# A change to a kernel

A Trainium2 kernel in raw Bass. Each change is traced through the code before it is run; then its result is given, and at the end why.

## The inputs

From the reference program:

~~~python
D_MODEL = 2048
BATCH = 1
SEQ = 256
DEPTH = 1
MEM_LEN = 256
N_BRANCH = 4
MIX_WIDTH = D_MODEL // 4
NSA_HEAD_DIM = 64
NSA_HEADS = MIX_WIDTH // NSA_HEAD_DIM
NSA_KV_GROUPS = 2
NSA_GQA = NSA_HEADS // NSA_KV_GROUPS
NSA_N_BRANCH = 3
NSA_CMP_LEN = 32
NSA_CMP_STRIDE = 16
NSA_SEL_BLOCK = 64
NSA_N_SEL = 16
NSA_WINDOW = 512
NSA_Q_BLOCK = 128
NSA_FORCE_SCORE = 1e6
HGRN_HEAD_DIM = 128
HGRN_HEADS = MIX_WIDTH // HGRN_HEAD_DIM
HGRN_CHUNK = 64
HGRN_F_MIN = 1e-6
POOL_WINDOWS = (2, 4, 8, 16)
POOL_GROUPS = 4
POOL_GROUP_DIM = MIX_WIDTH // POOL_GROUPS
SG_CHUNK = 128
SG_HEADS = 4
SG_HEAD_DIM = MIX_WIDTH // SG_HEADS
X_HEADS = 4
X_HEAD_DIM = 128
X_WIDTH = X_HEADS * X_HEAD_DIM
D_FF = 5632
CONV_WIDTH = 3
LN_EPS = 1e-5
NEG_INF = -1e30
DEEPNORM_ALPHA = (2 * DEPTH) ** 0.25
DEEPNORM_BETA = (8 * DEPTH) ** -0.25
W_IN_COLS = sum(IN_SPLITS)
N_MEM = 256
MLSTM_WIDTH = D_MODEL // 2
MLSTM_HEADS = 4
MLSTM_HEAD_DIM = MLSTM_WIDTH // MLSTM_HEADS
MLSTM_CHUNK = 64
def setup_inputs(seed=0):
    out = dict(first_inputs(seed))
    for name, value in second_inputs(seed + 1).items():
        if name != "x":
            out[name + "_2"] = value
    return out
def setup_inputs(seed=0):
    import zlib
    import numpy as np
    out = dict(_drawn_inputs(seed))
    spreads = {}
    factors = {'nsa_cmp_pos': 2.89,
     'hgrn_norm_g': 6.471,
     'pool_scale': 4.862,
     'sg_ln_g': 8.0,
     'sg_ln_b': 8.0,
     'sg_b': 5.568,
     'mem_ln_g': 8.0,
     'mem_ln_b': 7.231,
     'ffn_conv_b': 8.0,
     'conv_b_2': 8.0,
     'mh_g_2': 8.0,
     'rel_bias_2': 3.138}
    for name, (base, spread) in spreads.items():
        noise = np.random.default_rng([zlib.crc32(name.encode()), seed]).standard_normal(out[name].shape)
        drawn = base * np.exp(spread * noise) if base else spread * noise
        out[name] = jnp.asarray(drawn.astype(out[name].dtype))
    for name, factor in factors.items():
        out[name] = (out[name] * factor).astype(out[name].dtype)
    return out
~~~

## The kernel

This version passes the check below. Parts that the changes do not touch are left out, as marked.

~~~python
import itertools
from contextlib import ExitStack, contextmanager
import numpy as np
import concourse.bass as bass
from concourse import mybir
F32 = mybir.dt.float32
F32R = mybir.dt.float32r
ALU = mybir.AluOpType
ACT = mybir.ActivationFunctionType
AX = mybir.AxisListType.X
P = 128
T = 256
NT = T // P
D = 2048
DC = D // P
CB = 4
UNIT = CB * P
SLOTS = 4
NB = D // UNIT
# ... lines 20 to 22 left out
ALPHA = 2.0 ** 0.25
# ... lines 24 to 40 left out
UNITS = _n
# ... lines 42 to 63 left out
def shape_tables():
# ... lines 65 to 67 left out
    ident = np.eye(P)
    tri = (p <= np.arange(P)[None, :]) * 1.0
    ones = np.ones((P, P))
    core = np.concatenate([ident, tri, ones], 1)
# ... lines 72 to 83 left out
    mult = ((dist >= 0) & (dist <= 128)) * 1.0 + ((dist >= 0) & (dist % 4 == 0)) + ((dist >= 0) & (dist % 16 == 0))
# ... lines 85 to 93 left out
    at, n = {}, 0
    for k, v in parts.items():
        at[k] = (n, n + v.shape[1])
        n += v.shape[1]
    return at, np.concatenate(list(parts.values()), 1).astype(np.float32)
class Walk:
    def __init__(self):
        self.n, self.off = {}, {}
    def at(self, key, k=1):
        self.n[key] = self.n.get(key, 0) + k
        return self.n[key] + self.off.get(key, 0)
    def now(self, key):
        return self.n.get(key, 0) + self.off.get(key, 0)
# ... lines 107 to 116 left out
class Shadow:
    def __init__(self, first, end, blocks):
        self.first, self.end, self.blocks = BASE[first], BASE[end], blocks
        self.ends = list(itertools.accumulate(UNITS_OF[kind] for kind, _ in blocks))
# ... lines 121 to 126 left out
    def place(self, unit):
        n = self.complete(unit)
        return n, unit - self.first - (self.ends[n] - UNITS_OF[self.blocks[n][0]])
def narrow_blocks(tile):
    return [("N", tile[:, 0:2, :]), ("N", tile[:, 2:4, :])]
def two_blocks(nc, a, tables, out):
    tab_at, _ = shape_tables()
    ctx = ExitStack()
    with ctx:
        def place(name, at, shape, dt=F32):
            n = int(np.prod(shape[1:])) * 4
            assert at + n <= 229344, (name, at + n)
            return nc.alloc_sbuf_tensor_at(name, shape, dt, offset=at)
        def sem(name):
            return ctx.enter_context(nc.semaphore(name))
        KB = 1024
        W0 = 16512
        wraw = place("wraw", W0, [P, SLOTS, CB, UNIT])
        whi = place("whi", W0 + 32 * KB, [P, SLOTS, CB, UNIT], F32R)
        wlo = place("wlo", W0 + 64 * KB, [P, SLOTS, CB, UNIT], F32R)
        A0 = W0 + 96 * KB
# ... lines 148 to 152 left out
        alt_h, alt_l = alt_hl[:, 0], alt_hl[:, 1]
        hid = place("hid", X0, [P, FC, T])
        Y1 = X0 + 32 * KB
        Z0 = Y1 + 28 * KB + 512
        res = place("res", Z0, [P, DC, T])
        tok = place("tok", Z0, [P, NB, NT, UNIT])
        C0 = Z0 + 16 * KB
# ... lines 160 to 165 stand in the diff
        GAIN_AT = {"memory": (Z0, Z0 + 8 * KB), "x1": (Y1 + 12 * KB, Y1 + 20 * KB), "x2": (X0 + 4 * KB, X0 + 20 * KB),
                   "x3": (X0, X0 + 8 * KB), "x4": (Y1 + 12 * KB, Y1 + 20 * KB), "x5": (Y1 + 12 * KB, Y1 + 20 * KB),
                   "y": (X0, X0 + 8 * KB)}
        gain_t = {k: place(f"gain_{k}", at[0], [P, D]) for k, at in GAIN_AT.items()}
        bias_t = {k: place(f"bias_{k}", at[1], [P, D]) for k, at in GAIN_AT.items()}
        n_q = place("n_q", Y1, [P, 4, T])
        n_kv = place("n_kv", Y1 + 4 * KB, [P, 4, T])
# ... lines 173 to 183 left out
        st = place("st", Y1 + 28 * KB, [P, 76])
        bst = place("bst", C0 + 6 * P * 4, [P, NT, NB * 6])
        mv = place("mv", C0 + 6 * P * 4 + 192, [P, NT, 2])
        rstd = place("rstd", C0 + 6 * P * 4 + 224, [P, NT])
# ... lines 188 to 220 left out
        x_s = [place(f"x_s{t}", at, [P, 4, T]) for t, at in enumerate((Y1 + 12 * KB, Y1 + 20 * KB))]
# ... lines 222 to 225 left out
        d_in = [[place(f"d{x}{g}", at + 4 * j * KB, [P, 4, T] if x != "v" else [P, NT, MIX]) for j, x in enumerate("qkv")]
# ... lines 227 to 231 left out
        f_h = [place(f"f_h{j}", at, [P, CB, T], F32R) for j, at in ((0, Y1 + 12 * KB), (1, A0))]
        f_l = [place(f"f_l{j}", at, [P, CB, T], F32R) for j, at in ((0, Y1 + 24 * KB), (1, A0 + 4 * KB))]
# ... lines 234 to 236 left out
        l_in = [[place(f"l{x}{g}", at + 4 * j * KB, [P, 4, T] if x in "qk" else [P, NT, MIX]) for j, x in enumerate("qkvo")]
# ... lines 238 to 253 left out
        b_vec = [place(f"b_vec{n}", X0 + 16 * KB if n == 0 else Y1 + 24 * KB, [P, heads, SKEW])
                 for n, (_, heads) in enumerate(BIAS_HEADS)]
        b_hot = place("b_hot", Y1 + 22 * KB, [REL, SKEW])
        b_rel = place("b_rel", Y1 + 23 * KB + 512, [REL, 8])
        ps = ctx.enter_context(nc.psum_tensor("ps", [P, 8 * 512], F32))
# ... lines 259 to 273 left out
        lo_done = sem("lo_done")
        unit_done = sem("unit_done")
# ... lines 276 to 285 left out
        dve_step = sem("dve_step")
        tokens_again = [sem(f"tokens_again{q}") for q in range(NB)]
        gains_in = sem("gains_in")
# ... lines 289 to 306 left out
        silu_used = sem("silu_used")
        gate_used = sem("gate_used")
        hidden_ready = sem("hidden_ready")
        bias_made = sem("bias_made")
        bias_saved = sem("bias_saved")
        bias_out = sem("bias_out")
        sums_read = sem("sums_read")
# ... lines 314 to 319 stand in the diff
        def after(name):
            return OPERANDS.index(name) + 1
        APART = ("x1", "x2", "x5")
        def pieces(name, n=None):
            sizes = [8 if x in APART else 4 for x in WHOLE]
            at = WHOLE.index(name)
            return sum(sizes[:at]) + (sizes[at] if n is None else n)
# ... lines 327 to 346 left out
        def rows(w, r0, c0, cols=UNIT):
            return w[r0:r0 + UNIT, c0:c0 + cols].rearrange("(k p) n -> p k n", p=P)
# ... lines 349 to 354 left out
        def gains_loaded(name):
            return 32 * (NORMS.index(name) + 1)
# ... lines 357 to 363 left out
        block = ctx.enter_context(nc.Block())
        @block.sync
        def _(sp):
            w = Walk()
            def load(src, cols=UNIT, chunks=CB):
                g = w.at("unit")
                slot = (w.n["unit"] - 1) % SLOTS
                if w.n["unit"] > SLOTS:
                    sp.wait_ge(lo_done, g - SLOTS)
                sp.dma_start(wraw[:, slot, 0:chunks, 0:cols], src).then_inc(loaded[slot], 16)
            def column(mat, c0, cols=UNIT, k=D, r0=0):
                for u in range(k // UNIT):
                    load(rows(mat, r0 + u * UNIT, c0, cols), cols)
            def narrow_unit(src):
                g = w.at("unit")
                slot = (w.n["unit"] - 1) % SLOTS
                sp.wait_ge(lo_done, g - SLOTS)
                sp.dma_start(narrow(wraw[:, slot]), src.rearrange("(k p) n -> p k n", p=P)).then_inc(loaded[slot], 16)
            def narrow_column(mat, c0):
                for half in range(2):
                    for u in range(2):
                        narrow_unit(mat[u * 2 * UNIT:(u + 1) * 2 * UNIT, c0 + half * T:c0 + half * T + T])
            def tokens(dst, src, landed, which=range(NB)):
                for q in which:
                    sp.dma_start(dst[:, q], src.rearrange("(n p) d -> p n d", p=P)[:, :, q * UNIT:(q + 1) * UNIT]
                                 ).then_inc(landed[q], 16)
            def features(dst, src, landed, which=range(NB)):
                for q in which:
                    sp.dma_start(dst[:, CB * q:CB * q + CB, :], src[:, CB * q:CB * q + CB, :]).then_inc(landed[q], 16)
            features(res, a["x_features"], tokens_in, (0,))
            w.at("unit")
            for h in range(2):
                sp.dma_start(wraw[:, 0, 2 * h:2 * h + 2, :], rows(win, 0, C_Q)[:, 2 * h:2 * h + 2, :]).then_inc(first_half[h], 16)
# ... lines 397 to 416 left out
            def square(mat):
                with sp.Fori(0, NB // 2) as i, w.loop(i, 0, NB // 2, {"unit": 8}):
# ... lines 419 to 422 left out
            def ffn(gate, gate_c, up, up_c, down):
                with sp.Fori(0, FB) as i, w.loop(i, 0, FB, {"unit": 8}):
                    for mat, c0 in ((gate, gate_c), (up, up_c)):
                        for u in range(4):
                            load(mat[u * UNIT:(u + 1) * UNIT, bass.ds(i * UNIT + c0, UNIT)]
                                 .rearrange("(k p) n -> p k n", p=P))
                with sp.Fori(0, FB) as i, w.loop(i, 0, FB, {"unit": 4}):
# ... lines 430 to 432 left out
            sp.wait_ge(unit_done, BASE["merge"])
# ... lines 434 to 439 left out
            for g in range(2):
                for c0 in (0, 1024, 2048, 3072):
                    (narrow_column if g and c0 < 2048 else column)(win2, c0 + g * UNIT)
                    if g + c0 == 0:
                        load(a["gates_2"], DC * GATE_COLS, 1)
            for g in range(2):
                for c0 in (0, 1024, 2048):
                    (narrow_column if c0 < 2048 else column)(win2, C2_DQ + c0 + g * UNIT)
# ... lines 448 to 452 left out
            sp.wait_ge(piece_ready, pieces("mixed2"))
# ... lines 454 to 458 left out
            with sp.Fori(1, 4) as i, w.loop(i, 1, 3, {"unit": 12}):
# ... lines 460 to 466 left out
                            r = u % 2 * 2 * UNIT
                            narrow_unit(mat[r:r + 2 * UNIT, bass.ds(i * UNIT + u // 2 * T, T)])
            for units in ((0, 1, 2), (3,)):
                for cb in range(2):
                    for u in units:
                        load(rows(a["xo_2"][0], u * UNIT, cb * UNIT))
            column(a["xo_2"][0], 2 * UNIT)
# ... lines 474 to 483 stand in the diff
            w = Walk()
            def hi(n):
                for _ in range(n):
                    g = w.at("unit")
                    slot = (w.n["unit"] - 1) % SLOTS
                    act.wait_ge(loaded[slot], w.at(f"slot{slot}", 16))
                    if w.n["unit"] > SLOTS:
                        act.wait_ge(unit_done, g - SLOTS)
                    k, c = part_of(w.n["unit"] - 1)
                    act.activation(whi[:, slot, k, c], wraw[:, slot, k, c], ACT.Copy).then_inc(hi_done, 1)
            def hi_first():
                w.at("unit")
                for half in range(2):
                    act.wait_ge(first_half[half], 16)
                    c = slice(2 * half, 2 * half + 2)
                    for h in range(2):
                        x = act.activation(paired(whi[:, 0, c])[:, :, :, h, :], apart(wraw[:, 0, c])[:, :, h, :, :], ACT.Copy)
                    x.then_inc(hi_done if half else first_high, 1)
            def hi_by_pairs(n):
                for _ in range(n):
                    slot = w.at("unit") - 1
                    act.wait_ge(loaded[slot], w.at(f"slot{slot}", 16))
                    for h in range(2):
                        x = act.activation(paired(whi[:, slot])[:, :, :, h, :], apart(wraw[:, slot])[:, :, h, :, :], ACT.Copy)
# ... lines 508 to 510 left out
            def mapping(*ins):
                act.wait_ge(shifted, w.at("shifted"))
                for n, (dst, src, fn) in enumerate(ins):
                    x = act.activation(dst, src, fn)
                    if n == len(ins) - 1:
                        x.then_inc(mapped, 1)
# ... lines 517 to 519 left out
            def gains_for(name):
                act.dma_start(gain_t[name][:, :], norm_w[name][0].partition_broadcast(P)).then_inc(gains_in, 16)
                act.dma_start(bias_t[name][:, :], norm_w[name][1].partition_broadcast(P)).then_inc(gains_in, 16)
# ... lines 523 to 526 left out
            def high_of(dst, src, q, landed):
                act.wait_ge(tokens_in[q], landed)
                c = slice(CB * q, CB * q + CB)
# ... lines 530 to 532 left out
            def deviation():
                mapping((rstd[:, :], rstd[:, :], ACT.Sqrt))
# ... lines 535 to 540 left out
            def tile_deviation(h):
                mapping((rstd[:, h:h + 1], rstd[:, h:h + 1], ACT.Sqrt))
# ... lines 543 to 567 left out
            def save_gates():
# ... lines 569 to 571 left out
                act.wait_ge(unit_done, BASE["gates"] + CB * (n + 1))
# ... lines 573 to 671 left out
            def ffn(ahead, following):
                per = {"unit": 8, "silu": 1, **{f"slot{s}": 32 for s in range(4)}}
                def save_half(dst, bank, done):
                    act.wait_ge(unit_done, done)
# ... lines 676 to 703 left out
            act.wait_ge(unit_done, BASE["xq"])
            gains_for("x2")
            hi(3)
            act.wait_ge(unit_done, BASE["xq"] + 4)
# ... lines 708 to 736 left out
            act.dma_start(kept_dram.ap(), tok[:, :, :, :]).then_inc(kept_out, 16)
# ... lines 738 to 740 left out
            mapping((l_e[:, :, :], l_e[:, :, :], ACT.Exp))
            mapping((l_e[:, :, :], l_e[:, :, :], ACT.Ln))
            at_unit[0] = behind_lstm.first
            for g in range(2):
# ... lines 745 to 749 left out
                q, k, _, o = l_in[g]
                fill(behind_lstm, LSTM_FILL[g][0])
                if g == 0:
                    mapping((q[:, :, :], l_a[:, :, :], ACT.Silu))
                mapping((k[:, :, :], l_a[:, :, :], ACT.Silu))
                mapping((o[:, :, :], o[:, :, :], ACT.Sigmoid))
# ... lines 756 to 758 left out
                for qt in range(NT):
                    n = P * (qt + 1)
                    fill(behind_lstm, LSTM_FILL[g][1 + 2 * qt])
                    mapping((l_s[:, :, 0:n], l_s[:, :, 0:n], ACT.Exp), (st[:, 8:10], st[:, 8:10], ACT.Exp))
# ... lines 763 to 765 left out
                    mapping((st[:, 32:34], st[:, 32:34], ACT.Sqrt))
                hi(2)
                if g == 0:
                    mapping((l_in[1][0][:, :, :], l_a[:, :, :], ACT.Silu))
            for g in range(2):
                act.wait_ge(operand, after(f"ml1" if g == 0 else "di0"))
                if g == 0:
                    small(d_tab[:, :, :], tab("dil").rearrange("p (a n) -> p a n", a=2))
                    act.wait_ge(kept_out, 16)
                    act.dma_start(tok[:, :, :, :], kept_dram.ap()).then_inc(kept_in, 16)
# ... lines 776 to 781 left out
                for qt in range(NT):
# ... lines 783 to 787 left out
                    mapping((d_s[:, :, 0:n], d_s[:, :, 0:n], ACT.Exp))
# ... lines 789 to 800 left out
            for head in range(4):
                hi(4)
                mapping((x2_s[:, :, :], x2_s[:, :, :], ACT.Exp))
                hi(3 if head < 3 else 2)
                save_turned(x2_pt[:, :], ps[:, PT_:PT_ + 512])
                if head < 3:
                    hi(5)
            act.wait_ge(piece_ready, pieces("xb"))
            gains_for("x5")
# ... lines 810 to 817 stand in the diff
            w = Walk()
            def products(parts, units, hi, lo, bank, chunk=0, fresh=True, last=True, first_of=None,
                         begin=0, turning=None):
                for u in range(begin, units):
                    if turning:
                        name, plan = turning
                        for q in plan[u]:
# ... lines 825 to 828 left out
                    slot = (w.n["unit"] - 1) % SLOTS
                    if w.n["unit"] == 1:
                        pe.wait_ge(first_low, 1)
                    else:
                        pe.wait_ge(lo_done, n)
                    for k in range(CB):
                        if w.n["unit"] == 1 and k == 2:
                            pe.wait_ge(lo_done, n)
                        begun = set()
                        for kind, c, width, h, at in parts:
                            first = fresh and u == 0 and k == 0 and at // 512 not in begun
                            begun.add(at // 512)
                            stop = last and u == units - 1 and k == CB - 1
                            kc = chunk + u * CB + k
                            for n, (wt, op) in enumerate(((whi, hi), (whi, lo), (wlo, hi))):
                                wk = wt[:, slot, k, c:c + width]
# ... lines 845 to 854 left out
                    ins.then_inc(unit_done, 1)
            def double(bank, units, hi, first_of=None, turning=None):
                for u in range(units):
# ... lines 858 to 864 left out
                    slot = (w.n["unit"] - 1) % SLOTS
                    for k in range(CB):
                        for s in range(CB):
                            mm(ps[:, bank + s * UNIT:bank + s * UNIT + 2 * T], whi[:, slot, k, s * P:s * P + P],
                               hi[:, CB * u + k, :, :], u + k == 0, False)
                    pe.wait_ge(lo_done, n)
                    for k in range(CB):
                        for s in range(CB):
                            x = mm(ps[:, bank + s * UNIT:bank + s * UNIT + T], wlo[:, slot, k, s * P:s * P + P],
                                   hi[:, CB * u + k, 0, :], False, u + 1 == units and k + 1 == CB)
                    x.then_inc(unit_done, 1)
            def narrow_products(units, hi, bank, first_of=None, begin=0):
                for u in range(begin, units):
                    pe.wait_ge(lo_done, w.at("unit"))
                    slot = (w.n["unit"] - 1) % SLOTS
                    wh, wl = narrow(whi[:, slot]), narrow(wlo[:, slot])
                    for k in range(2 * CB):
# ... lines 882 to 884 left out
                        for s in range(2):
                            o, c = bank + s * UNIT, slice(s * P, s * P + P)
                            mm(ps[:, o:o + UNIT], wh[:, k, c], both_halves(hi)[:, kc], kc == 0, False)
                            x = mm(ps[:, o:o + T], wl[:, k, c], hi[:, kc, :], False, kc == DC - 1)
                    x.then_inc(unit_done, 1)
            def narrow_column(hi=act_h, first_of=None):
                for half in range(2):
                    b = w.at("block")
                    pe.wait_ge(block_saved, b - 2)
                    narrow_products(2, hi, ((w.n["block"] - 1) % 2) * 1024, first_of if half == 0 else None)
            def column(parts=F_BLOCK, units=4, hi=act_h, lo=act_l, first_of=None, chunk=0, last=True, turning=None):
                b = w.at("block")
# ... lines 897 to 902 left out
            def gate_columns():
# ... lines 904 to 906 left out
                pe.wait_ge(lo_done, w.at("unit"))
                slot = (w.n["unit"] - 1) % SLOTS
# ... lines 909 to 912 left out
                ins.then_inc(unit_done, 1)
# ... lines 914 to 928 left out
            def saved():
                pe.wait_ge(block_saved, w.now("block"))
            def mm(o, left, right, start, stop):
                return pe.matmul(o, left, right, start=start, stop=stop, skip_group_check=True)
# ... lines 933 to 955 left out
            def tile_unit(unit, h, hi, lo, bank, chunk, first, last):
                slot = (unit - 1) % SLOTS
# ... lines 958 to 966 left out
            def turn_probs(s, heads, keys):
                if w.n.get("turned", 0):
                    pe.wait_ge(turned_saved, w.now("turned"))
# ... lines 970 to 976 left out
            def probs_kept():
                pe.wait_ge(turned_saved, w.now("turned"))
# ... lines 979 to 983 left out
            def make_bias(n, bank):
                first, heads = BIAS_HEADS[n]
                pe.wait_ge(small_in, 16 * SMALL["bias"])
# ... lines 987 to 996 left out
            pe.wait_ge(block_saved, w.now("block") - 2)
# ... lines 998 to 1098 left out
            def last_column(name, hi, lo):
                w.at("block")
                products(T_BLOCK, 1, hi, lo, PC, last=False)
                first = w.now("unit") + 1
                for u in range(3):
                    pe.wait_ge(lo_done, first + u)
                    x = tile_unit(first + u, 0, hi, lo, PC, CB * (u + 1), False, u == 2)
                x.then_inc(tile_done, 1)
                for u in range(3):
# ... lines 1108 to 1110 left out
                    tile_unit(w.at("unit"), 1, hi, lo, PC, CB * (u + 1), False, u == 2).then_inc(unit_done, 1)
# ... lines 1112 to 1115 left out
            def gate_apart(name):
                base = w.now("unit")
                both = [ps[:, s * UNIT:(s + 1) * UNIT].rearrange("p (x t) -> p x t", x=2) for s in range(CB)]
                for u in range(4):
# ... lines 1120 to 1123 left out
                    slot = (base + u) % SLOTS
                    for k in range(CB):
                        for s in range(CB):
                            mm(both[s][:, :, 0:P], whi[:, slot, k, s * P:s * P + P], act_hl[:, CB * u + k, :, 0:P],
                               u + k == 0, False)
                for u in range(4):
# ... lines 1130 to 1132 left out
                    pe.wait_ge(lo_done, w.at("unit"))
                    slot = (base + u) % SLOTS
                    for k in range(CB):
                        for s in range(CB):
                            mm(both[s][:, :, P:T], whi[:, slot, k, s * P:s * P + P], act_hl[:, CB * u + k, :, P:T], False, False)
                            x = mm(both[s][:, 0, :], wlo[:, slot, k, s * P:s * P + P], act_hl[:, CB * u + k, 0, :], False,
                                   u + k == 2 * CB - 2)
                    x.then_inc(unit_done, 1)
            def ffn(first_of, by_tiles=False):
                def gate_up(first=False):
                    pe.wait_ge(conv_done, w.now("conv") + 1)
# ... lines 1144 to 1154 left out
                def piece(fresh, last, parity):
                    pe.wait_ge(hidden_ready, w.at("hidden"))
                    for cb in range(NB):
                        if fresh and cb == 0:
                            pe.wait_ge(conv_done, w.now("conv") + 1)
                        elif fresh and cb == 2:
                            pe.wait_ge(silu_used, w.at("used"))
                        products(T_BLOCK, 1, f_h[parity], f_l[parity], cb * 1024, fresh=fresh, last=last)
# ... lines 1163 to 1166 left out
                piece(False, False, 1)
                if not by_tiles:
                    piece(False, True, 0)
                    return
                pe.wait_ge(hidden_ready, w.at("hidden"))
                for h in range(NT):
                    for cb in range(NB):
# ... lines 1174 to 1184 stand in the diff
            w.at("block")
            gate_apart("x1")
            saved()
            pe.wait_ge(kv_in, 32)
            scores = (PC, 0)
            answers = (PO, 0)
            for qt in range(NT):
                for j in range(4):
                    o = scores[qt] + j * T
                    x = mm(ps[:, o:o + T], x_q[:, j, qt * P:qt * P + P], x_k[:, j, :], True, True)
                x.then_inc(result_ready, 1)
            stay_warm(1024, 5)
            for qt in range(NT):
# ... lines 1198 to 1200 left out
                for j in range(4):
                    for kt in range(NT):
                        o = answers[qt] + j * P
                        x = mm(ps[:, o:o + P], x_v[:, kt, j * P:j * P + P], x_pt[:, kt, j * P:j * P + P], j + kt == 0, kt == 1)
# ... lines 1205 to 1207 left out
            first = w.now("unit") + 1
            at = [w.now("block") % 2 * 1024, (w.now("block") + 1) % 2 * 1024, PC]
            for h in range(NT):
                for c in range(3):
                    if h == 0:
                        pe.wait_ge(lo_done, first + c)
                        b = w.at("block")
                        if c < 2:
                            pe.wait_ge(block_saved, b - 2)
                        tile_unit(first + c, h, alt_h, alt_l, at[c], 0, True, True).then_inc(tile_done, 1)
                    else:
# ... lines 1219 to 1221 left out
                        tile_unit(w.at("unit"), h, alt_h, alt_l, at[c], 0, True, True).then_inc(unit_done, 1)
# ... lines 1223 to 1233 left out
            pe.wait_ge(block_saved, w.now("block") - 1)
# ... lines 1235 to 1239 left out
            mm(ps[:, PC:PC + 4], tri, l_lf[:, 0, :], True, True)
            mm(ps[:, PC + 4:PC + 8], tri, l_lf[:, 1, :], False, False)
            mm(ps[:, PC + 4:PC + 8], ones, l_lf[:, 0, :], False, True).then_inc(result_ready, 1)
            column(T_BLOCK)
            for g in range(2):
                q, k, v, _ = l_in[g]
# ... lines 1246 to 1250 left out
                for qt in range(NT):
                    n = P * (qt + 1)
                    for j in range(2):
                        for kt in range(qt + 1):
                            mm(ps[:, PC + j * T + kt * P:PC + j * T + kt * P + P],
                               l_i[:, kt, 2 * g + j:2 * g + j + 1].to_broadcast([P, P]), ident, True, True)
                    for j in range(2):
                        for c in range(2):
                            x = mm(ps[:, PC + 512 + j * T:PC + 512 + j * T + n], q[:, 2 * j + c, qt * P:qt * P + P],
# ... lines 1260 to 1306 left out
            for head in range(4):
# ... lines 1308 to 1328 left out
                pe.wait_ge(turned_saved, w.now("turned"))
# ... lines 1330 to 1338 left out
                pe.wait_ge(turned_saved, w.now("turned"))
# ... lines 1340 to 1355 left out
        def _(dve):
            w = Walk()
            told = [0]
            def lo(n):
                for _ in range(n):
                    g = w.at("rounded")
                    slot = (w.n["rounded"] - 1) % SLOTS
                    dve.wait_ge(hi_done, g)
                    k, c = part_of(w.n["rounded"] - 1)
                    dve.tensor_tensor(wlo[:, slot, k, c], wraw[:, slot, k, c], whi[:, slot, k, c].bitcast(F32),
                                      ALU.subtract).then_inc(lo_done, 1)
            def lo_first():
                w.at("rounded")
                for half in range(2):
# ... lines 1370 to 1374 left out
                    x.then_inc(lo_done if half else first_low, 1)
            def lo_by_pairs(n):
                for _ in range(n):
                    slot = w.at("rounded") - 1
                    dve.wait_ge(hi_done, slot + 1)
# ... lines 1380 to 1382 left out
                    x.then_inc(lo_done, 1)
            def lo_to(unit):
                lo(max(0, unit - w.n.get("rounded", 0)))
            def link(ins):
                ins.then_inc(dve_step, 1)
                dve.wait_ge(dve_step, w.at("step"))
# ... lines 1389 to 1393 left out
            ahead = [0]
# ... lines 1395 to 1408 left out
            def tt(dst, x, y, op):
                return dve.tensor_tensor(dst, x, y, op)
# ... lines 1411 to 1426 left out
            def arrived(units):
                dve.wait_ge(unit_done, w.at("unit", units))
                b = w.at("block")
                return pair(w.n["block"] - 1)
            def kept(ins):
                ins.then_inc(block_saved, 1)
                dve.wait_ge(block_saved, w.now("block"))
# ... lines 1434 to 1478 left out
            def low(name, hi, dst, q, bank=None):
# ... lines 1480 to 1482 left out
                tt(dst[:, c, :], four(ps[:, bank:bank + 1024]), hi[:, c, :].bitcast(F32), ALU.subtract).then_inc(piece_ready, 1)
                assert w.at("piece") == pieces(name, q + 1)
            def low_of(name, hi, dst, src, q):
                dve.wait_ge(high_ready, w.at("high"))
                c = slice(CB * q, CB * q + CB)
                tt(dst[:, c, :], src[:, c, :], hi[:, c, :].bitcast(F32), ALU.subtract).then_inc(piece_ready, 1)
# ... lines 1489 to 1506 left out
            def normal(name, t, q, signal):
                c = slice(q * UNIT, (q + 1) * UNIT)
                for h in range(NT):
                    dve.scalar_tensor_tensor(t[:, q, h, :], t[:, q, h, :], mv[:, h, 0:1], gain_t[name][:, c],
                                             ALU.subtract, ALU.mult).then_inc(dve_step, 1)
                    w.at("step")
                for h in range(NT):
                    dve.wait_ge(dve_step, w.now("step") - 1 + h)
# ... lines 1515 to 1517 left out
            def norm(name, t, hi, dst, rounds=(0, 0, 0, 0)):
                deviation()
                dve.wait_ge(gains_in, gains_loaded(name))
# ... lines 1521 to 1535 left out
            def tile_normal(name, h, which):
                for q in which:
                    c, x = slice(q * UNIT, (q + 1) * UNIT), tok[:, q, h, :]
                    dve.scalar_tensor_tensor(x, x, mv[:, h, 0:1], gain_t[name][:, c], ALU.subtract, ALU.mult).then_inc(dve_step, 1)
                    w.at("step")
                for n, q in enumerate(which):
                    c, x = slice(q * UNIT, (q + 1) * UNIT), tok[:, q, h, :]
                    dve.wait_ge(dve_step, w.now("step") - len(which) + 1 + n)
                    dve.scalar_tensor_tensor(x, x, rstd[:, h:h + 1], bias_t[name][:, c], ALU.mult, ALU.add).then_inc(normed, 1)
            def tile_low(name, hi, dst, i):
# ... lines 1546 to 1549 left out
                tt(dst[:, c, t], four(ps[:, bank:bank + UNIT]), hi[:, c, t].bitcast(F32), ALU.subtract).then_inc(piece_ready, 1)
# ... lines 1551 to 1579 left out
            dve.wait_ge(gains_in, gains_loaded("memory"))
# ... lines 1581 to 1777 left out
            def ffn(conv):
# ... lines 1779 to 1785 left out
                def gate_up(i, between=None):
# ... lines 1787 to 1791 left out
                    dve.wait_ge(unit_done, u - 4)
                    if conv:
# ... lines 1794 to 1804 left out
                        tt(f_a[:, :, :], f_a[:, :, :], wide(tap("cb"), T), ALU.add).then_inc(conv_done, 1)
# ... lines 1806 to 1813 left out
                    dve.wait_ge(unit_done, u)
# ... lines 1815 to 1819 left out
                def piece(k, parity, first):
                    if not first:
                        w.at("unit", 4)
                        dve.wait_ge(unit_done, w.now("unit") - 8)
                    src = hid[:, k, :] if isinstance(k, slice) else hid[:, bass.ds(k, 4), :]
                    dve.tensor_copy(f_h[parity][:, :, :], src).then_inc(dve_step, 1)
# ... lines 1826 to 1842 left out
                dve.wait_ge(hidden_ready, w.now("hidden"))
                if not conv:
                    return
                for cb in range(NB):
                    dve.wait_ge(unit_done, w.now("unit") - 3 + cb)
                    joined(tok, cb, ps[:, cb * 1024:cb * 1024 + 1024]).then_inc(sums_read, 1)
# ... lines 1849 to 1856 left out
            dve.wait_ge(tile_done, w.at("tile"))
# ... lines 1858 to 1861 left out
            dve.wait_ge(gains_in, gains_loaded("x1"))
# ... lines 1863 to 1866 left out
            dve.wait_ge(unit_done, w.at("unit", 4))
# ... lines 1868 to 1873 left out
            dve.wait_ge(unit_done, w.at("unit", 4))
# ... lines 1875 to 1882 left out
            def below_top(t):
                tt(x_s[t][:, :, :], scores[t], wide(top[t], T), ALU.subtract).then_inc(shifted, 1)
# ... lines 1885 to 1907 left out
            for c in range(3):
                dve.wait_ge(tile_done, w.at("tile"))
# ... lines 1910 to 1913 left out
            dve.wait_ge(gains_in, gains_loaded("x2"))
            tile_normal("x2", 0, (0, 1))
            for c in range(2):
                dve.wait_ge(unit_done, w.at("unit"))
# ... lines 1918 to 1926 left out
            dve.wait_ge(unit_done, w.at("unit"))
# ... lines 1928 to 1977 left out
            for g in range(2):
                q, k, _, o = l_in[g]
# ... lines 1980 to 2039 left out
            for g in range(2):
# ... lines 2041 to 2048 left out
                for qt in range(NT):
# ... lines 2050 to 2055 left out
                    link(tt(d_s[:, :, 0:n], four(ps[:, PC:PC + 1024])[:, :, 0:n], d_bias[:, :, T - n:T], ALU.add))
# ... lines 2057 to 2065 left out
                    at = (slice(None), slice(12, 16), slice(qt * P, qt * P + P))
# ... lines 2067 to 2080 left out
            residuals(tok, (7, 1, 4, 4), 357, memory_low)
            ahead[0] = 0
            norm("x4", tok, alt_h, alt_l, (362, 363, 364, 0))
            def keys():
                lo_to(w.now("unit") + 2 + 3)
                for _ in scaled_keys(x_k, 512 ** -0.5):
                    lo_to(w.now("unit") + 2 + 3)
            def xb_piece(h, src):
                c = slice(4 * h, 4 * h + 4)
                split(act_h[:, c, :], act_l[:, c, :], src, piece=True)
            def values_queries(pieces_ready=0):
                lo_to(w.now("unit") + 4 + 3)
                kept(copy(x_v[:, :, :], two(arrived(4))))
                lo_to(w.now("unit") + 4)
                for h in range(pieces_ready):
                    xb_piece(h, x2_o[:, 4 * h:4 * h + 4, :])
                lo_to(w.now("unit") + 2 + 3)
                kept(summed(x_q[:, 0:2, :], arrived(2)))
                before(w.now("unit") + 2)
                kept(summed(x_q[:, 2:4, :], arrived(2)))
            lo_to(w.now("unit") + 4 + 3)
            kept(dve.tensor_scalar(x_k[:, :, :], four(arrived(4)), 512 ** -0.5, None, ALU.mult))
            values_queries()
            for head in range(4):
# ... lines 2105 to 2108 left out
                else:
                    lo_to(w.now("unit") + 6)
# ... lines 2111 to 2116 left out
            residuals(tok, (7, 1, 4), 424)
            lo_to(422)
            dve.wait_ge(tile_done, w.at("tile"))
            link(tile_sum(3, 0, PC))
            tile_statistics(3, 0)
            ahead[0] = 0
            tile_deviation(0)
            dve.wait_ge(gains_in, gains_loaded("x5"))
            tile_normal("x5", 0, (0, 1))
            tile_normal("x5", 0, (2,))
            tile_low("x5", act_h, act_l, 0)
            tile_low("x5", act_h, act_l, 1)
            tile_normal("x5", 0, (3,))
            dve.wait_ge(unit_done, w.at("unit", 4))
            w.at("block")
            kept(tile_sum(3, 1, PC))
# ... lines 2133 to 2158 stand in the diff
    nc = bacc.Bacc("TRN2", target_bir_lowering=False, num_devices=1)
    arrays, aps = {}, {}
    for name, value in inputs.items():
        v = np.ascontiguousarray(value)
        arrays[f"in_{name}"] = v
        aps[name] = nc.dram_tensor(f"in_{name}", v.shape, mybir.dt.from_np(v.dtype), kind="ExternalInput").ap()
    _, table = shape_tables()
# ... lines 2166 to 2183 left out
~~~

## The check

Each version is built for the chip and then run in the instruction-level simulator with its race detector on. The run must end, and the outputs must be finite and agree with the reference within bounds. A version can fail by a data race, a semaphore race, a deadlock, NaN or inf, wrong values, a read of memory that it has not written, or a refusal by the build. The simulator fills memory that was never written with NaN and refuses most reads of bytes that still belong to an earlier tile.

## Change 1, to the kernel above

~~~diff
--- before.py
+++ after.py
@@ -160,6 +160,8 @@
         core = place("core", C0, [P, 3 * P])
         pcol = place("pcol", C0 + 3 * P * 4, [P, ROW_TILES, P])
         ident, tri, ones = (core[:, P * j:P * j + P] for j in range(3))
+        minus_ident = place("minus_ident", W0, [P, P])
+        mean_diag = place("mean_diag", W0 + 4 * P, [P, P])
         prow = place("prow", Y1 + 26 * KB, [P, ROW_TILES, P])
         mem2 = place("mem2", Y1, [P, DC, T])
         mtok = place("mtok", X0 + 16 * KB, [P, NB, NT, UNIT])
@@ -314,6 +316,13 @@
         tile_done = sem("tile_done")
         answer_ready = sem("answer_ready")
         out_done = sem("out_done")
+        first_moments = sem("first_moments")
+        first_scaled = sem("first_scaled")
+        first_step = sem("first_step")
+        first_answer = sem("first_answer")
+        half_block = sem("half_block")
+        mean_ready = sem("mean_ready")
+        shift_ready = sem("shift_ready")
         OPERANDS = ["turn_params", "nsa", "xa", "gates2", "ml0", "ml1", "di0"]
         WHOLE = ["x", "memory", "branches", "mixed", "x1", "x2", "x3", "mixed2", "mem2", "x4", "xb", "x5"]
         SMALL = {"nsa": 3, "hgrn": 5, "pool": 10, "sgu": 10, "bias": 12, "gates2": 14, "ml0": 15, "ml1": 16, "di0": 18, "di1": 19}
@@ -474,10 +483,16 @@
             column(a["xo_2"][0], 3 * UNIT)
             ffn(a["w1_2"][0], 0, a["w3_2"][0], 0, a["w2_2"][0])
             assert w.n["unit"] == UNITS
-            for h in range(NT):
-                for q in range(NB):
-                    sp.wait_ge(answer_ready, NB * h + q + 1)
-                    sp.dma_start(out[0, h * P:h * P + P, q * UNIT:(q + 1) * UNIT], tok[:, q, h, :]).then_inc(out_done, 16)
+            def answer(h, q):
+                sp.dma_start(out[0, h * P:h * P + P, q * UNIT:(q + 1) * UNIT], tok[:, q, h, :]).then_inc(out_done, 16)
+            sp.wait_ge(answer_ready, 1)
+            answer(0, 0)
+            for q in range(1, NB):
+                sp.wait_ge(first_answer, q)
+                answer(0, q)
+            for n, q in enumerate((3, 0, 1, 2)):
+                sp.wait_ge(answer_ready, 2 + n)
+                answer(1, q)
             sp.wait_ge(out_done, 16 * NT * NB)
         @block.scalar
         def _(act):
@@ -810,8 +825,12 @@
             hi(11)
             norm_apart(act_h)
             ffn(0, "y")
-            for h in range(NT):
-                mapping((rstd[:, h:h + 1], rstd[:, h:h + 1], ACT.Sqrt))
+            mapping((rstd[:, 0:1], rstd[:, 0:1], ACT.Sqrt))
+            act.wait_ge(first_moments, 1)
+            for q in range(NB):
+                t = tok[:, q, 0, :]
+                act.activation(t, t, ACT.Identity, bias=st[:, 0:1], scale=rstd[:, 0:1]).then_inc(first_scaled, 1)
+            mapping((rstd[:, 1:2], rstd[:, 1:2], ACT.Sqrt))
             assert w.n["unit"] == UNITS
         @block.tensor
         def _(pe):
@@ -1174,11 +1193,24 @@
                         unit = w.now("unit") - NB + cb + 1 if h else w.at("unit")
                         pe.wait_ge(lo_done, unit)
                         slot = (unit - 1) % SLOTS
-                        for k in range(CB):
-                            for n, (wt, op) in enumerate(((whi, f_h[0]), (whi, f_l[0]), (wlo, f_h[0]))):
-                                x = mm(ps[:, cb * 1024 + h * UNIT:cb * 1024 + h * UNIT + UNIT], op[:, k, h * P:h * P + P],
-                                       wt[:, slot, k, :], False, k == CB - 1 and n == 2)
+                        parted = h and cb == NB - 1
+                        for c0, c1 in ((0, T), (T, UNIT)) if parted else ((0, UNIT),):
+                            o = cb * 1024 + h * UNIT
+                            for k in range(CB):
+                                for n, (wt, op) in enumerate(((whi, f_h[0]), (whi, f_l[0]), (wlo, f_h[0]))):
+                                    x = mm(ps[:, o + c0:o + c1], op[:, k, h * P:h * P + P],
+                                           wt[:, slot, k, c0:c1], False, k == CB - 1 and n == 2)
+                            if parted and c0 == 0:
+                                x.then_inc(half_block, 1)
                         x.then_inc(unit_done if h else tile_done, 1)
+                pe.wait_ge(first_moments, 1)
+                pe.wait_ge(gains_in, gains_loaded("y"))
+                for q in range(NB - 1):
+                    mm(ps[:, q * 1024:q * 1024 + UNIT], minus_ident[:, :], bias_t["y"][:, q * UNIT:(q + 1) * UNIT], True, False)
+                pe.wait_ge(mean_ready, 1)
+                for q in range(NB - 1):
+                    mm(ps[:, q * 1024:q * 1024 + UNIT], mean_diag[:, :], gain_t["y"][:, q * UNIT:(q + 1) * UNIT], False, True
+                       ).then_inc(shift_ready, 1)
             assert w.n["block"] % 2 == 0
             square(alt_h, alt_l, "mixed", ("mixed", ((), (3,), (), ())))
             last_column("x1", alt_h, alt_l)
@@ -2133,26 +2165,66 @@
             tile_statistics(3, 1)
             second_tile("x5", 422)
             ffn(False)
-            ahead[0] = 0
-            for h in range(NT):
-                for cb in range(NB):
-                    if h:
-                        dve.wait_ge(unit_done, w.now("unit") - 3 + cb)
-                    else:
-                        dve.wait_ge(tile_done, w.at("tile"))
-                    o = cb * 1024 + h * UNIT
-                    link(dve.scalar_tensor_tensor(tok[:, cb, h, :], tok[:, cb, h, :], ALPHA, ps[:, o:o + UNIT], ALU.mult, ALU.add))
-                    link(dve.bn_stats(bst[:, h, 6 * cb:6 * cb + 6], tok[:, cb, h, :]))
+            dve.wait_ge(lo_done, UNITS)
+            link(dve.tensor_scalar(minus_ident[:, :], ident, -1.0, None, ALU.mult))
+            def last_sum(cb, h, c0=0, c1=UNIT):
+                t, o = tok[:, cb, h, c0:c1], cb * 1024 + h * UNIT
+                link(dve.scalar_tensor_tensor(t, t, ALPHA, ps[:, o + c0:o + c1], ALU.mult, ALU.add))
+            def last_statistics(cb, h):
+                link(dve.bn_stats(bst[:, h, 6 * cb:6 * cb + 6], tok[:, cb, h, :]))
+            def last_moments(h):
                 link(dve.bn_aggr(mv[:, h, :], bst[:, h, :]))
                 to_act(dve.tensor_scalar(rstd[:, h:h + 1], mv[:, h, 1:2], EPS, None, ALU.add))
                 link(dve.reciprocal(rstd[:, h:h + 1], rstd[:, h:h + 1]))
-                dve.wait_ge(gains_in, gains_loaded("y"))
-                for q in range(NB):
-                    c, t = slice(q * UNIT, (q + 1) * UNIT), tok[:, q, h, :]
-                    link(dve.scalar_tensor_tensor(t, t, mv[:, h, 0:1], gain_t["y"][:, c], ALU.subtract, ALU.mult))
-                    dve.scalar_tensor_tensor(t, t, rstd[:, h:h + 1], bias_t["y"][:, c], ALU.mult, ALU.add).then_inc(answer_ready, 1)
+            def columns(q):
+                return slice(q * UNIT, (q + 1) * UNIT)
+            for cb in range(NB):
+                dve.wait_ge(tile_done, w.at("tile"))
+                last_sum(cb, 0)
+                last_statistics(cb, 0)
+            last_moments(0)
+            dve.scalar_tensor_tensor(st[:, 0:1], mv[:, 0, 0:1], -1.0, rstd[:, 0:1], ALU.mult, ALU.mult
+                                     ).then_inc(first_moments, 1)
+            dve.wait_ge(gains_in, gains_loaded("y"))
+            mine = tok[:, 0, 0, :]
+            for cb in range(NB - 1):
+                dve.wait_ge(unit_done, w.now("unit") - 3 + cb)
+                last_sum(cb, 1)
+                last_statistics(cb, 1)
+                t = tok[:, cb, 1, :]
+                link(tt(t, t, gain_t["y"][:, columns(cb)], ALU.mult))
+                if cb == 0:
+                    dve.wait_ge(first_scaled, 1)
+                    link(tt(mine, mine, gain_t["y"][:, columns(0)], ALU.mult))
+                elif cb == 1:
+                    tt(mine, mine, bias_t["y"][:, columns(0)], ALU.add).then_inc(answer_ready, 1)
+            dve.wait_ge(half_block, 1)
+            last_sum(NB - 1, 1, 0, T)
+            dve.wait_ge(unit_done, w.now("unit"))
+            last_sum(NB - 1, 1, T, UNIT)
+            last_statistics(NB - 1, 1)
+            last_moments(1)
+            dve.tensor_scalar(mean_diag[:, :], ident, mv[:, 1, 0:1], rstd[:, 1:2], ALU.mult, ALU.mult).then_inc(mean_ready, 1)
+            t = tok[:, NB - 1, 1, :]
+            link(dve.scalar_tensor_tensor(t, t, mv[:, 1, 0:1], gain_t["y"][:, columns(NB - 1)], ALU.subtract, ALU.mult))
+            dve.scalar_tensor_tensor(t, t, rstd[:, 1:2], bias_t["y"][:, columns(NB - 1)], ALU.mult, ALU.add
+                                     ).then_inc(answer_ready, 1)
+            for q in range(NB - 1):
+                dve.wait_ge(shift_ready, q + 1)
+                t = tok[:, q, 1, :]
+                dve.scalar_tensor_tensor(t, t, rstd[:, 1:2], ps[:, q * 1024:q * 1024 + UNIT], ALU.mult, ALU.subtract
+                                         ).then_inc(answer_ready, 1)
             assert w.n["unit"] == UNITS
             assert w.n["rounded"] == UNITS
+        @block.gpsimd
+        def _(pool):
+            pool.wait_ge(gains_in, gains_loaded("y"))
+            for q in range(1, NB):
+                c, t = slice(q * UNIT, (q + 1) * UNIT), tok[:, q, 0, :]
+                pool.wait_ge(first_scaled, q + 1)
+                pool.tensor_tensor(t, t, gain_t["y"][:, c], ALU.mult).then_inc(first_step, 1)
+                pool.wait_ge(first_step, q)
+                pool.tensor_tensor(t, t, bias_t["y"][:, c], ALU.add).then_inc(first_answer, 1)
 def kernel(**inputs):
     import concourse.bacc as bacc
     from concourse.bass_utils import run_bass_kernel_spmd
~~~

### Trace

1. The diff in order.
 - `minus_ident` at W0 and `mean_diag` at W0+512 B, each [P,P] F32, lie over `wraw` slot 0.
 - Seven semaphores are added.
 - SP: output DMAs follow `answer_ready`, `first_answer`, then `answer_ready` 2..5 for q = 3,0,1,2.
 - ACT: sqrt of `rstd` column 0, four Identity activations on `tok[:, q, 0, :]`, sqrt of column 1.
 - PE: the last unit of tile 1 is split into columns 0:256 and 256:512, with `half_block` between; then matmuls go into PSUM at q*1024 for q = 0..2.
 - DVE: the tail is rewritten around `last_sum`, `last_statistics` and `last_moments`, with `mean_diag` and the final answers.
 - Pool: a new block multiplies by gain and adds bias for tile 0, q = 1..3.

2. Can the new tables overwrite live weights? A [128,128] F32 table takes 512 B per partition, so the two cover W0..W0+1024 B, within slot 0 of `wraw`. DVE first does `dve.wait_ge(lo_done, UNITS)`. Each `lo` waits for `hi_done`, and `hi` waits for `loaded[slot]`. At UNITS every load has landed, and both ACT and DVE reads of `wraw` have finished. PE reads `whi` and `wlo`, not `wraw`. The write is free of hazards. `ident` lies in `core` at C0 and is the source.

3. Do the tables exist before PE reads them? `minus_ident` is written through `link`, before the instruction that increments `first_moments`; PE waits for `first_moments` 1. `mean_diag` carries `mean_ready`, which PE waits for. PE also waits `gains_in` for "y" before reading `bias_t` and `gain_t`. Both operands are F32 in SBUF, the moving width is 512 columns, and the output is one bank. Closed by those waits.

4. Are the PSUM numbers right? Bank = float offset / 512. Tile 0 of cb uses bank 2cb, tile 1 uses bank 2cb+1. The extra matmuls use banks 0, 2 and 4. DVE read them in `last_sum(cb, 0)`, each linked before `first_moments`. Start=True clears the bits of that bank only, so banks 1, 3 and 5 keep their sums. The second product has start=False and adds. The result is -bias + mean·rstd·gain. DVE then forms t·rstd minus that, with t = value·gain, which gives (value-mean)·rstd·gain + bias. The algebra closes. `shift_ready` reaches 1,2,3 and DVE waits q+1.

5. Tile 0 scaling. ACT computes rstd·t + st, with st = -mean·rstd. The reciprocal into `rstd` is linked before the st instruction, and ACT waits `first_moments`. ACT then writes `tok[:, q, 0, :]`; DVE meanwhile handles `tok[:, cb, 1, :]`, other bytes. `mine` (q=0) is multiplied after `first_scaled` 1 and linked; the add follows at cb=1. Pool waits `first_scaled` 2,3,4 for q = 1,2,3. Between its multiply and add it waits `first_step` 1,2,3, so the Q7 cores are ordered too. Pool touches SBUF only. No access here is unordered.

6. Can anything deadlock? ACT's second `mapping` is behind four activations that need only `first_moments`, already raised. PE's extra waits stand after all `unit_done` increments, so DVE can reach `mean_ready`. `answer_ready` runs 1 for (0,0), then 2 for q=3 and 3,4,5 for q=0,1,2, which matches SP's list. `out_done` reaches 8·16 = 128 = 16·NT·NB. `first_answer` reaches 3. The dropped `ahead[0] = 0` concerns helper lines left out; no verdict rests on it.

7. The split unit. For h=1, cb=3, `o` = 3072+512 = 3584, the start of bank 7.
 - First trip: c0,c1 = 0,256. Twelve matmuls write floats 3584..3839. The last carries `x.then_inc(half_block, 1)`.
 - Second trip: c0,c1 = 256,512. Twelve more write 3840..4095. The last carries `unit_done`.
 For h=0, or cb=0..2, there is one trip at 0:512. All contributions to columns 0:256 are complete at `half_block`, so the value DVE reads is right as bytes.

8. Who may touch bank 7 after `half_block`? PE continues at once: no wait stands between the increment and the second trip's matmuls. DVE has:
 `dve.wait_ge(half_block, 1)`
 `last_sum(NB - 1, 1, 0, T)`
 and this reads `ps[:, 3584:3840]`, bank 7, all 128 partitions. Only afterwards comes `dve.wait_ge(unit_done, w.now("unit"))`.
 Are the two accesses ordered by something else? `half_block` orders only the first twelve matmuls before the read. Nothing on PE waits for that read, and the wait for the remaining twelve comes behind it. The columns are disjoint, but the Trainium skill's PSUM page states that a TensorE write and a VectorE read collide per bank and 32-partition quadrant, disjoint columns included, and that the chip neither arbitrates nor stalls. Both cover every quadrant.

9. Could timing keep them apart? After `unit_done` for cb=2, DVE does the sum, `bn_stats` and the gain multiply of 512 columns each, all linked, while PE runs 12 matmuls of 256 columns and then 12 more. DVE may arrive during the second dozen or after it, but this is no ordering; a detector that goes by bank sees an unordered pair either way. The old code waited for `unit_done` of the whole block before reading bank 7, and gave each tile its own bank, so the pair is new.

10. Other neighbours. Against the extra matmuls in banks 0, 2 and 4, DVE may still read banks 1, 3, 5 and 7, which are different banks. The last reads of banks 0, 2 and 4 come after `shift_ready` q+1, while PE may be writing the bank for q+1: banks 0 and 2 differ. These close by bank number.

11. Weighing. Tables, semaphore counts, algebra and Pool ordering all close. The one open place is bank 7 between `half_block` and the final `unit_done`: a TensorE write and a VectorE read of one bank with no order. It is expected to be reported as a PSUM bank conflict. What remains uncertain is whether the detector judges by bank or by bytes; by bytes, the columns are disjoint and the version would pass. The forecast is a data race.

Verdict before the run: it fails with a data race (chance of passing: 30 in 100).

### Result

The version failed with a data race.

~~~text
PsumBankConflict: PSUM bank conflict (core 0): DVE READ(ps) and the earlier PE WRITE(ps) both use PSUM bank 7, partitions 0-31, and nothing orders them: the earlier instruction is PE instruction #16939 and engine DVE is only synchronized with PE instructions through #16927.
Prior Instruction I-14795 :  PE Matmult out=[dt.float32@ps_set+3840:[[4096, 128], [1, 256]]] in=[dt.float32r@wlo_51_set+1792:[[8192, 128], [1, 256]], dt.float32r@f_h0_145_set+896:[[1024, 128], [1, 128]]] start_tensor_calc=False stop_tensor_calc=True tile_size=(128, 128) tile_position=(0, 0)  update:S[unit_done]++1
Current Instruction I-17811 : DVE TensorScalarPtr wait:S[half_block]>=1 out=[dt.float32@tok_57_set+3584:[[4096, 128], [1, 256]]] in=[dt.float32@tok_57_set+3584:[[4096, 128], [1, 256]], 1.189207115002721, dt.float32@ps_set+3584:[[4096, 128], [1, 256]]] op0=AluOpType.mult reverse0=False op1=AluOpType.add reverse1=False apply_transpose=False is_tensor_scalar_addr=False is_scalar_tensor_tensor=True is_tensor_tensor_scan=False negate_second_output=False  update:S[dve_step]++1
~~~

## Trying a fix

Step 8 found this fault: DVE #I-17811 reads `ps` floats 3584..3839 after `half_block`, synchronized through PE #16927, while PE #16939 writes 3840..4095, all bank 7. The second trip needs another bank; bank 6 is free after `first_moments`, which keeps the overlap.

~~~diff
--- before.py
+++ after.py
@@ -1196,9 +1196,12 @@
                         parted = h and cb == NB - 1
                         for c0, c1 in ((0, T), (T, UNIT)) if parted else ((0, UNIT),):
-                            o = cb * 1024 + h * UNIT
+                            aside = bool(parted and c0 > 0)
+                            if aside:
+                                pe.wait_ge(first_moments, 1)
+                            o = cb * 1024 + (0 if aside else h * UNIT)
                             for k in range(CB):
                                 for n, (wt, op) in enumerate(((whi, f_h[0]), (whi, f_l[0]), (wlo, f_h[0]))):
                                     x = mm(ps[:, o + c0:o + c1], op[:, k, h * P:h * P + P],
-                                           wt[:, slot, k, c0:c1], False, k == CB - 1 and n == 2)
+                                           wt[:, slot, k, c0:c1], aside and k + n == 0, k == CB - 1 and n == 2)
                             if parted and c0 == 0:
                                 x.then_inc(half_block, 1)
@@ -2200,7 +2203,8 @@
                     tt(mine, mine, bias_t["y"][:, columns(0)], ALU.add).then_inc(answer_ready, 1)
             dve.wait_ge(half_block, 1)
-            last_sum(NB - 1, 1, 0, T)
+            last_sum(NB - 1, 1)
             dve.wait_ge(unit_done, w.now("unit"))
-            last_sum(NB - 1, 1, T, UNIT)
+            t, o = tok[:, NB - 1, 1, T:UNIT], (NB - 1) * 1024
+            link(tt(t, t, ps[:, o + T:o + UNIT], ALU.add))
             last_statistics(NB - 1, 1)
             last_moments(1)
~~~

After `half_block` PE writes bank 6, not bank 7, and `first_moments` orders that write behind the DVE read of bank 6 for tile 0. DVE reads all of bank 7, then adds bank 6 after `unit_done`. The new wait needs only tile 0 work, so no cycle arises. Columns 256:512 of bank 7 are read without a stop flag, as `double` already leaves them. A hidden fault in the rewritten tail remains possible. Chance of passing: 82 in 100.

The patched version passed the check.

The run confirms that the patched version passes the check in the simulator; it was not run on a chip. The patch cures the fault: the overlap stays, with the second twelve matmuls in bank 6. It costs a PE wait and 256 more columns of DVE work: the first sum covers all of bank 7, and an add from bank 6 replaces the second sum. `first_moments` also stands behind `dve.wait_ge(lo_done, UNITS)`, a count that tile 0's products of the last unit wait for too. It needs no tile 1 sum of the last four units, so the new wait closes no cycle.

## Why change 1 failed

The deciding rule is in the Trainium skill's PSUM page: two engines must be ordered per bank and 32-partition quadrant, even at disjoint columns. Before the change, the wait for `unit_done` of the whole block protected the read of bank 7.

A chip would be harmed when the accesses overlap: the page reports `PSUM_COLLISION`, status 1004 and wrong data for colliding reads. How often these two would overlap was not measured.

The trace in hindsight. The forecast was right. Steps 7 and 8 decided it, and both hold. The doubt in step 11, whether the detector goes by bank or by bytes, is settled: it names the bank although the columns are disjoint. Step 6 left the dropped `ahead[0] = 0` on lines not printed; the patched version does not restore it and passes. The tables over `wraw`, the Pool block and the shift matmuls, closed in steps 2 to 6 and 10, are unchanged in the patched version.

To carry over. When a change signals part of an accumulation so that another engine can read early, compute the PSUM bank and quadrants of the part read and of the matmuls still to come. If they coincide, disjoint columns do not help: the read waits on the last matmul into that bank, or the remaining matmuls wait for the read, or they go to another bank whose last reader they wait for, and the parts are added afterwards.
